# A change to a kernel

A Trainium2 kernel in Tile. Each change is traced through the code before it is run; then its result is given, and at the end why.

## The inputs

From the reference program:

~~~python
D_MODEL = 1024
BATCH = 1
SEQ = 512
DEPTH = 1
MEM_LEN = 256
MIX_WIDTH = D_MODEL
HGRN_WIDTH = MIX_WIDTH // 2
MLSTM_WIDTH = MIX_WIDTH - HGRN_WIDTH
HGRN_HEADS = 4
HGRN_HEAD_DIM = HGRN_WIDTH // HGRN_HEADS
MLSTM_HEADS = 4
MLSTM_HEAD_DIM = MLSTM_WIDTH // MLSTM_HEADS
CONV_WIDTH = 5
XATTN_HEADS = 4
XATTN_HEAD_DIM = D_MODEL // XATTN_HEADS
D_FF = 4 * D_MODEL
CHUNK = 64
NORM_EPS = 1e-6
MLSTM_FGATE_BIAS = 3.0
IN_SPLITS = (HGRN_WIDTH, HGRN_WIDTH, HGRN_WIDTH, HGRN_WIDTH, HGRN_WIDTH,
             MLSTM_WIDTH, MLSTM_WIDTH, MLSTM_WIDTH, MLSTM_WIDTH,
             MLSTM_HEADS, MLSTM_HEADS, MLSTM_HEADS, MLSTM_HEADS)
D_IN = 5 * HGRN_WIDTH + 4 * MLSTM_WIDTH + 4 * MLSTM_HEADS
kernel_name = "bidir_hgrn2_mlstm_hybrid_encoder"
_drawn_inputs = setup_inputs
def setup_inputs(seed: int = 0) -> dict:
    key = jax.random.key(seed)
    ks = jax.random.split(key, 20)
    def nrm(k, shape, scale):
        return jax.random.normal(k, shape, jnp.float32) * scale
    def gain(k, shape):
        return 1.0 + 0.05 * jax.random.normal(k, shape, jnp.float32)
    fgate_offset = jnp.concatenate([jnp.zeros((D_IN - 2 * MLSTM_HEADS,), jnp.float32),
                                    jnp.full((2 * MLSTM_HEADS,), MLSTM_FGATE_BIAS, jnp.float32)])
    return {
        "x": nrm(ks[0], (BATCH, SEQ, D_MODEL), 1.0),
        "mem": nrm(ks[1], (BATCH, MEM_LEN, D_MODEL), 1.0),
        "norm_mix": gain(ks[2], (DEPTH, D_MODEL)),
        "norm_xattn": gain(ks[3], (DEPTH, D_MODEL)),
        "norm_mem": gain(ks[4], (DEPTH, D_MODEL)),
        "norm_mlp": gain(ks[5], (DEPTH, D_MODEL)),
        "norm_final": gain(ks[6], (D_MODEL,)),
        "w_in": nrm(ks[7], (DEPTH, D_MODEL, D_IN), D_MODEL ** -0.5),
        "b_in": nrm(ks[8], (DEPTH, D_IN), 0.02) + fgate_offset,
        "hgrn_lb_logits": nrm(ks[9], (2, DEPTH, HGRN_WIDTH), 0.5),
        "hgrn_norm": gain(ks[10], (DEPTH, HGRN_WIDTH)),
        "mlstm_conv_w": nrm(ks[11], (DEPTH, CONV_WIDTH, 2 * MLSTM_WIDTH), CONV_WIDTH ** -0.5),
        "mlstm_conv_b": nrm(ks[12], (DEPTH, 2 * MLSTM_WIDTH), 0.02),
        "mlstm_norm": gain(ks[13], (DEPTH, MLSTM_WIDTH)),
        "w_out": nrm(ks[14], (DEPTH, MIX_WIDTH, D_MODEL), MIX_WIDTH ** -0.5),
        "w_xq": nrm(ks[15], (DEPTH, D_MODEL, D_MODEL), D_MODEL ** -0.5),
        "w_xkv": nrm(ks[16], (DEPTH, D_MODEL, 2 * D_MODEL), D_MODEL ** -0.5),
        "w_xo": nrm(ks[17], (DEPTH, D_MODEL, D_MODEL), D_MODEL ** -0.5),
        "w_up": nrm(ks[18], (DEPTH, D_MODEL, D_FF), D_MODEL ** -0.5),
        "w_down": nrm(ks[19], (DEPTH, D_FF, D_MODEL), D_FF ** -0.5),
    }
def setup_inputs(seed=0):
    import zlib
    import numpy as np
    out = dict(_drawn_inputs(seed))
    spreads = {}
    factors = {'norm_xattn': 8.0,
     'norm_mem': 8.0,
     'hgrn_norm': 2.713,
     'mlstm_conv_b': 8.0,
     'mlstm_norm': 3.136,
     'norm_mlp': 6.197}
    for name, (base, spread) in spreads.items():
        noise = np.random.default_rng([zlib.crc32(name.encode()), seed]).standard_normal(out[name].shape)
        drawn = base * np.exp(spread * noise) if base else spread * noise
        out[name] = __import__('jax').numpy.asarray(drawn.astype(out[name].dtype))
    for name, factor in factors.items():
        out[name] = (out[name] * factor).astype(out[name].dtype)
    return out
~~~

## The kernel

This version passes the check below. Parts that the changes do not touch are left out, as marked.

~~~python
from contextlib import ExitStack
from itertools import chain
import numpy as np
import concourse.bass as bass
import concourse.tile as tile
from concourse import mybir
from concourse._compat import with_exitstack
F32 = mybir.dt.float32
F32R = mybir.dt.float32r
U8 = mybir.dt.uint8
AF = mybir.ActivationFunctionType
ALU = mybir.AluOpType
AX = mybir.AxisListType
PSUM = bass.MemoryType.PSUM
P = 128
S = 512
D = 1024
M = 256
KT = D // P
# ... lines 20 to 34 left out
LEVELS = (1, 2, 4, 8, 16, 32, 64)
def _split_order():
# ... lines 37 to 40 left out
    seq = t("in", 0, 1536) + [("d", "gate", 0, 0)]
    for g in (0, 512, 1024, 2048):
        seq += d("in", g, 2)
    for g in (0, 512, 1024):
        seq += d("in", g + 256, 2)
    seq += d("in", 2304, 2) + d("in", 2560, 2) + d("in", 3072, 2)
    seq += t("in", 0, 3584) + d("in", 4096, 2) + d("in", 4352, 2)
    seq += d("in", 2816, 2) + d("in", 3328, 2)
    seq += d("kv", 0, 8) + t("kv", 0, 1024) + t("kv", 0, 1536)
    seq += t("out", 0, 0) + t("out", 0, 512)
    seq += d("xq", 0, 8)
    seq += t("xo", 0, 0) + t("xo", 4, 512, 2)
    for f in range(4):
        for g in range(2):
            seq += d("up", 1024 * f + 256 * g, 2) + d("up", 1024 * f + 512 + 256 * g, 2)
        seq += [("t", "down", 8 * f + 2 * g + k, 0) for g in range(2) for k in (0, 4)]
        seq += [("t", "down", 8 * f + 2 * g + 4, 512) for g in range(2)]
    seq += [("t", "down", 8 * f + 2 * g, 512) for f in range(4) for g in range(2)]
    seq += t("xo", 0, 512, 2)
    return seq
SEQ = _split_order()
SIDX = {key: i for i, key in enumerate(SEQ)}
NSTREAM = SIDX["d", "up", 0, 0]
@with_exitstack
def trunk(ctx: ExitStack, tc: tile.TileContext, x, mem, wpk, vec, cst, lmask, rmask, rows, out):
# ... lines 66 to 71 stand in the diff
    cnt = [0]
    def nm(s):
        cnt[0] += 1
        return f"{s}_{cnt[0]}"
    def T(tag, w, bufs, dt=F32):
        return (sb if w == 516 else big).tile([P, w], dt, tag=tag, name=nm(tag), bufs=bufs)
    def mmb():
        return psm.tile([P, 512], F32, tag="mm", name=nm("mm"))
    def smb():
        return pss.tile([P, 512], F32, tag="sm", name=nm("sm"))
    def tiny(w):
        return sb.tile([P, w], F32, tag=f"tiny{w}", name=nm("tiny"), bufs=2 if w == 8 else 6)
    def ap(t, off, *dims):
        a = t[:, :]
        return bass.AP(a.tensor, a.offset + off, [list(a.ap[0])] + [list(d) for d in dims])
    A16 = lambda: T("as", 2624, 2)
    A4 = lambda dt=F32: T("a4", 1024, 10, dt)
    T2 = lambda: T("t2", 516, 5)
    G4 = lambda dt=F32: T("gate", 1024, 2, dt)
    RG = lambda: T("rg", 1024, 1)
    VV = lambda: T("vv", 516, 8)
    XT = lambda: [T("xT", 4096, 2, F32R) for _ in range(2)]
    YT1 = lambda dt=F32R: T("yT", 1024, 8, dt)
# ... lines 95 to 102 stand in the diff
    xfull = [xin[t // 2][:, (t % 2) * 1280:(t % 2) * 1280 + 1025] for t in range(4)]
    xtile = [z[:, 0:1024] for z in xfull]
    misc = sb.tile([P, 64], F32, name="misc")
    nh = misc[:, 0:1]
    nh0 = misc[:, 1:2]
    ones = T2()
    gp.memset(ones[:, 0:P], 1.0)
    gp.memset(nh0, -0.5)
    for t in range(4):
        gp.memset(xfull[t][:, 1024:1025], float(np.sqrt(EPS * D)))
    nh_made = sc.activation(nh, nh0, AF.Copy)
    def behind(a, b):
        tc.add_manual_dep(a.ins, b.ins.name, mybir.DependencyInfo(mybir.DependencyClass.NoSync, mybir.DependencyReason.DATA),
                          reason="order of an engine")
# ... lines 117 to 120 left out
    behind(nc.scalar.dma_start(out=cs, in_=cst[:, 0:NC1]), row_load)
# ... lines 122 to 125 left out
    def keep_busy(n):
        for _ in range(n):
# ... lines 128 to 130 left out
    with tc.manual_schedule(engines={mybir.EngineType.PE}):
        keep_busy(6)
        spread(0)
        keep_busy(4)
    def small_setup():
# ... lines 136 to 145 stand in the diff
        sc.activation(le, le, AF.Exp)
        v.reciprocal(lr, le)
        v.tensor_tensor(out=le, in0=le, in1=lr, op=ALU.mult)
        v.tensor_tensor(out=lb[:, 0:8], in0=le, in1=le, op=ALU.subtract)
        v.tensor_scalar(out=lb[:, 8:16], in0=lb[:, 0:8], scalar1=-1.0, scalar2=1.0, op0=ALU.mult, op1=ALU.add)
# ... lines 151 to 153 left out
    selr = sb.tile([P, 8], F32R, name="selr")
    lb = misc[:, 10:26]
    negb = misc[:, 2:10]
    def rstd_of(ss, w, n):
# ... lines 158 to 160 left out
        gp.tensor_tensor(out=r, in0=ms, in1=nh.to_broadcast([P, w]), op=ALU.pow)
# ... lines 162 to 165 left out
    def tick():
        for _ in range(rate[0]):
            tick1()
    def tick1():
        if chains:
            turn[0] += 1
            g = chains[turn[0] % min(2, len(chains))]
            try:
                next(g)
# ... lines 175 to 183 left out
    def load(i):
        if i >= NSTREAM or i in st_tiles:
            return
        t = T("st", 1024, 3)
        nc.sync.dma_start(out=t, in_=wpk[i])
        st_tiles[i] = t
    def split(i):
# ... lines 191 to 194 left out
        hi, lo = T("wh", 1024, 3, F32R), T("wl", 1024, 3, F32R)
        made = split_out(hi, lo, s)
        hl_tiles[i] = (hi, lo)
        return made[1]
    def weights(key):
        i = SIDX[key]
        with (tc.high_priority() if i > 2 else ExitStack()):
# ... lines 202 to 208 stand in the diff
        pe.matmul(ps, lhsT=ah, rhs=bh, start=first, stop=False)
        pe.matmul(ps, lhsT=ah, rhs=bl, start=False, stop=False)
        pe.matmul(ps, lhsT=al, rhs=bh, start=False, stop=last)
    def xk(tiles, n=512):
        o = []
        for k in range(8):
            t = tiles[k // 4]
            b = (k % 4) * 2 * n
            o.append((t[:, b:b + n], t[:, b + n:b + 2 * n]))
        return o
    def proj_d(mat, c0, xs, n=512, count=2):
        for j in range(count):
# ... lines 221 to 227 left out
            yield ps
            tick()
    def proj_t(mat, k0, c0, xs, ntile=4, pre=None, late=False):
        acc = [mmb() for _ in range(ntile)]
        def part(t, q, w):
            for k in range(2):
                kk = 2 * q + k
                xh, xl = xs[kk][0][:, t * P:t * P + P], xs[kk][1][:, t * P:t * P + P]
                z = slice(k * 512, k * 512 + 512)
                mm3(acc[t], xh, xl, w[0][:, z], w[1][:, z], kk == 0, kk == 7)
        for q in range(2 if late else 3):
            w = weights(("t", mat, k0 + 2 * q, c0))
            for t in range(ntile):
                part(t, q, w)
                if t % 2 == 1:
                    tick()
        if pre is not None:
            pre()
        tail = [(q, weights(("t", mat, k0 + 2 * q, c0))) for q in range(2 if late else 3, 4)]
        for t in range(ntile):
            for q, w in tail:
                part(t, q, w)
            yield t, acc[t]
# ... lines 251 to 263 left out
    def x_stat(t):
        ss = tiny(1)
        if t == 0:
            s0, s1 = tiny(1), tiny(1)
            sc.activation(junk[:, 512:1025], xfull[t][:, 512:1025], AF.Square, scale=1.0 / 32, accum_out=s1)
            xg = xfull[t][:, 0:512]
            v.scalar_tensor_tensor(out=junk0[:, 0:512], in0=xg, scalar=1.0 / D, in1=xg, op0=ALU.mult, op1=ALU.mult, accum_out=s0)
            v.tensor_tensor(out=ss, in0=s0, in1=s1, op=ALU.add)
# ... lines 272 to 274 left out
        gp.tensor_tensor(out=rx[t], in0=ss, in1=nh, op=ALU.pow)
# ... lines 276 to 282 left out
    def x_split(t, g):
        p3 = tp[t, g][:, :].rearrange("p (k t) -> p k t", t=P)
        split_out(ap(xT[g], t * P, [1024, 4], [1, P]), ap(xT[g], 512 + t * P, [1024, 4], [1, P]), p3)
    acc_v = [mmb() for _ in range(4)]
# ... lines 287 to 341 left out
    def bias_row(i):
        b = T2()
        nc.sync.dma_start(out=b[:, 0:512], in_=rows[1 + i // 2:2 + i // 2, (i % 2) * 512:(i % 2) * 512 + 512].to_broadcast([P, 512]))
# ... lines 345 to 348 left out
    for t, ps in enumerate(acc_v):
# ... lines 350 to 352 left out
        vh.append(d)
    ys = [None] * 8
    def hgrn_evac(p, which, psums, st):
        for j, ps in psums:
            h = 2 * p + j
            if which == 0:
                sg = T2()
                bq = vc[:, V_Q + h:V_Q + h + 1]
                sc.activation(sg[:, 0:512], ps, AF.Sigmoid, bias=bq)
                qt = T2()
                v.scalar_tensor_tensor(out=qt[:, 0:512], in0=ps, scalar=bq, in1=sg[:, 0:512], op0=ALU.add, op1=ALU.mult)
                st[h] = {"q": qt}
            else:
                dr = which - 1
                s_ = st[h]
# ... lines 368 to 375 left out
                oml, lbc = lb[:, 8 + c:9 + c], lb[:, c:c + 1]
                v.tensor_scalar(out=sg, in0=sg, scalar1=oml, scalar2=lbc, op0=ALU.mult, op1=ALU.add)
                v.tensor_scalar(out=kk, in0=kk, scalar1=oml, scalar2=None, op0=ALU.mult)
    def hgrn_pair(p):
# ... lines 380 to 402 stand in the diff
                                tc.add_manual_dep(mm.ins, o.ins.name,
                                                  mybir.DependencyInfo(mybir.DependencyClass.NoSync, mybir.DependencyReason.DATA),
                                                  reason="both heads together")
        def kcomb(j, L):
            return sc.activation(kc[j].rearrange("p (b e j) -> p b e j", e=2, j=L),
# ... lines 408 to 439 stand in the diff
                for c in range(3):
# ... lines 441 to 448 stand in the diff
                ps = smb()
                for c in range(3):
                    z = slice(c * P, c * P + P)
                    pe.matmul(ps[:, z], lhsT=kT[j][dr][:, z], rhs=vh[dr + c][:, h * P:h * P + P], start=True, stop=True)
                c = 2 * dr
                sc.activation(St[j][dr][:, c * P:c * P + P], ps[:, c * P:c * P + P], AF.Copy)
                for n in range(2):
                    o, c = c, c + (-1 if dr else 1)
                    z = dr * 640 + c * P
                    v.scalar_tensor_tensor(out=St[j][dr][:, c * P:c * P + P], in0=St[j][dr][:, o * P:o * P + P], scalar=f[j][:, z:z + 1],
                                           in1=ps[:, c * P:c * P + P], op0=ALU.mult, op1=ALU.add)
            yield
        outs = []
        for j, h in enumerate(hs):
            ps = smb()
            for t in range(4):
                z = slice(t * P, t * P + P)
                terms = [(A[j][:, z], vh[t][:, h * P:h * P + P])]
                if t > 0:
                    terms.append((q2[j][:, 512 + t * P:640 + t * P], St[j][0][:, t * P - P:t * P]))
                if t < 3:
                    terms.append((q2[j][:, z], St[j][1][:, z]))
                for n, (a, b) in enumerate(terms):
                    pe.matmul(ps[:, z], lhsT=a, rhs=b, start=n == 0, stop=n == len(terms) - 1)
            o = T2()
            sc.activation(o[:, 0:512], ps, AF.Copy)
            outs.append(head_out(o, hst[h]["gate"], V_HN + h, h))
            next(outs[j])
            if j == 1:
                scored.add(p)
            yield
        for g in outs:
            yield from g
    def update(q2, k, f, L):
        nb = 512 // (2 * L)
        qa = ap(q2, 0, [512 + L, 2], [2 * L, nb], [1, L])
        ta = ap(f, 512 + L, [-(512 + L), 2], [2 * L, nb], [0, L])
        op = v.tensor_tensor(out=qa, in0=qa, in1=ta, op=ALU.mult)
        ka = ap(k, 0, [512 + L, 2], [2 * L, nb], [1, L])
        tb = ap(f, L, [512 - L, 2], [2 * L, nb], [0, L])
        v.tensor_tensor(out=ka, in0=ka, in1=tb, op=ALU.mult)
        fa = ap(f, 0, [512, 2], [2 * L, nb])
        fb = ap(f, L, [512, 2], [2 * L, nb])
        v.tensor_tensor(out=fa, in0=fa, in1=fb, op=ALU.mult)
        return [op]
    def head_out(o, gate, gcol, idx):
        junk = T2()
# ... lines 496 to 499 left out
        r, _ = rstd_of(ss, 4, P)
        v.tensor_tensor(out=o[:, 0:512].rearrange("p (t e) -> p t e", e=P),
                        in0=o[:, 0:512].rearrange("p (t e) -> p t e", e=P),
                        in1=r.unsqueeze(2).to_broadcast([P, 4, P]), op=ALU.mult)
        yield
        ps = smb()
# ... lines 506 to 510 left out
        split_out(ys[idx][0], ys[idx][1], gate)
        yield
# ... lines 513 to 516 left out
        ps = mmb()
# ... lines 518 to 524 left out
    def gates_chain():
        grow = ml["grow"]
        ps = smb()
        for t in range(4):
            pe.transpose(ps[:, t * P:t * P + P], grow[:, t * P:t * P + P], ident)
        gt = sb.tile([P, 64], F32, name="gt")
# ... lines 531 to 550 left out
        for _ in range(4):
            yield
# ... lines 553 to 555 left out
        for i, c in enumerate((C_INC, C_SUF, C_ISUF, C_PRE, C_ONE)):
            pe.matmul(pb[:, i * 32:i * 32 + 32], lhsT=tri[:, c:c + P], rhs=lf, start=True, stop=True)
        bd = sb.tile([P, 128], F32, name="bd")
# ... lines 559 to 562 left out
        for dr in range(2):
            v.tensor_tensor(out=bg(0, dr), in0=igd(dr), in1=pg(2 * dr, dr), op=ALU.subtract)
            v.tensor_tensor(out=bg(1, dr), in0=igd(dr), in1=pg(2 * dr + 1, dr), op=ALU.add)
        for dr in range(2):
# ... lines 567 to 569 left out
        yield
        lp = A4()
        gp.memset(lp[:, 0:512], 0.0)
        for dr in range(2):
            v.tensor_copy(ap(lp, dr * 32, [P, 4], [1, 4]), ap(lf, dr * 4, [8, 4], [1, 4]))
            v.tensor_copy(ap(lp, 64 + dr * 32, [P, 4], [1, 4]), igd(dr))
        ps = smb()
# ... lines 577 to 579 left out
        sc.activation(lrow[0:64, 0:512], ps[0:64, :], AF.Copy)
        sc.activation(grow[0:64, 0:512], ps[64:128, :], AF.Copy)
        rm = lp[:, 512:1024]
        nc.sync.dma_start(out=rm[0:64, 0:512], in_=rmask)
        yield
        fm = A4()
        Fr, mr = fm[:, 0:512], fm[:, 512:1024]
        gp.memset(Fr[0:64, 0:512], 0.0)
        gp.memset(mr[0:64, 0:512], 0.0)
        def rows_ap(t, dr):
# ... lines 590 to 592 left out
            return bass.AP(a.tensor, a.offset + 511, [list(a.ap[0]), [-1, 512]])
        for dr in range(2):
            v.tensor_tensor_scan(out=rows_ap(mr, dr), data0=rows_ap(lrow, dr), data1=rows_ap(grow, dr),
                                 initial=0.0, op0=ALU.add, op1=ALU.max)
        yield
        for dr in range(2):
            v.tensor_tensor_scan(out=rows_ap(Fr, dr), data0=rows_ap(rm, dr), data1=rows_ap(lrow, dr),
                                 initial=0.0, op0=ALU.mult, op1=ALU.add)
        yield
        ps = smb()
        for t in range(4):
            pe.transpose(ps[:, t * 64:t * 64 + 64], mr[0:64, t * P:t * P + P], ident[0:64, 0:64])
        em = sb.tile([P, 32], F32, name="em")
        sc.activation(em[:, :].rearrange("p (w g h) -> p w g h", g=2, h=4), ap(ps, 0, [64, 4], [32, 2], [1, 4]), AF.Exp, scale=-1.0)
        ml["em"] = em
        mc = sb.tile([P, 32], F32, name="mc")
        sc.activation(mc[:, :].rearrange("p (w g h) -> p w g h", g=2, h=4), ap(ps, 0, [64, 4], [32, 2], [1, 4]), AF.Copy)
        pm = smb()
        for dr in range(2):
# ... lines 612 to 616 left out
        for dr in range(2):
# ... lines 618 to 634 left out
        for t, ps in proj_t("in", 0, 3584, xs):
# ... lines 636 to 659 left out
    def mlstm_chain(h, gate):
        q, k = mq[h][:, 0:512], mq[h][:, 512:1024]
        St = A16()
# ... lines 663 to 665 left out
        kw = lambda dr: St[:, 1032 + dr * 388:1032 + dr * 388 + 384]
        cst_ = lambda c, dr: St[:, 1032 + dr * 388 + c * 129:1032 + dr * 388 + c * 129 + 129]
        for dr in range(2):
# ... lines 669 to 686 left out
        ps = smb()
# ... lines 688 to 690 left out
        for dr in range(2):
# ... lines 692 to 694 left out
        for dr in range(2):
# ... lines 696 to 698 left out
        for dr in range(2):
# ... lines 700 to 702 left out
        for dr in range(2):
# ... lines 704 to 744 left out
        for j, ps in enumerate(proj_d("in", c0, xs)):
# ... lines 746 to 782 left out
    for t in range(2):
# ... lines 784 to 791 left out
        r, _ = rstd_of(ss, 1, D)
# ... lines 793 to 798 left out
    for k in range(8):
        ps = smb()
# ... lines 801 to 803 left out
        hi, lo = ms[k]
# ... lines 805 to 808 left out
    kT = [A4(F32R) for _ in range(4)]
    for i in range(4):
        for j, ps in enumerate(proj_d("kv", 256 * i, ms, 256)):
            split_out(kT[i][:, j * 512:j * 512 + 256], kT[i][:, j * 512 + 256:j * 512 + 512], ps[:, :256])
    mvx = {}
    for c in range(2):
        for t, ps in proj_t("kv", 0, 1024 + 512 * c, ms, 2):
            d = A4(F32R)
            split_out(d[:, 0:512], d[:, 512:1024], ps)
# ... lines 818 to 827 left out
    def stats(ssum, t, c):
        junk = T2()
        return sc.activation(junk[:, 0:512], xr[t, c], AF.Square, accum_out=ssum[:, 2 * t + c:2 * t + c + 1])
    def proj_res(mat, k0, src, tgt, st, pre=None, late=False):
        for c in range(2):
            for t, ps in proj_t(mat, k0, 512 * c, src, pre=pre if c == 0 else None, late=late and c == 0):
                v.tensor_tensor(out=xr[t, c], in0=ps, in1=xr[t, c], op=ALU.add)
                stats(st, t, c)
                transp(tgt, t, c)
    def transp(tgt, t, c):
        dst, gcol = tgt
        ps = smb()
        for k in range(4):
            pe.transpose(ps[:, k * P:k * P + P], xr[t, c][:, k * P:k * P + P], ident)
        for k in range(4):
            g = vc[:, gcol + 4 * c + k:gcol + 4 * c + k + 1]
            hi = dst[c][:, k * 1024 + t * P:k * 1024 + t * P + P]
            lo = dst[c][:, k * 1024 + 512 + t * P:k * 1024 + 512 + t * P + P]
            sc.activation(hi, ps[:, k * P:k * P + P], AF.Copy, scale=g)
            v.scalar_tensor_tensor(out=lo, in0=ps[:, k * P:k * P + P], scalar=g, in1=hi.bitcast(F32), op0=ALU.mult, op1=ALU.subtract)
    def rstd_tok(st, n=1.0):
        s4 = tiny(4)
        v.tensor_tensor(out=s4[:, :].unsqueeze(2), in0=ap(st, 0, [2, 4], [1, 1]), in1=ap(st, 1, [2, 4], [1, 1]), op=ALU.add)
        ms_ = tiny(4)
        v.tensor_scalar(out=ms_, in0=s4, scalar1=1.0 / D, scalar2=EPS, op0=ALU.mult, op1=ALU.add)
# ... lines 853 to 859 left out
    gp.tensor_tensor(out=esc[:, 0:4], in0=ms1, in1=nh.to_broadcast([P, 4]), op=ALU.pow)
# ... lines 861 to 864 left out
    def xattn_chain(h):
        sp = [smb(), smb()]
        for t in range(4):
            ps = sp[t // 2][:, (t % 2) * 256:(t % 2) * 256 + 256]
            for j in range(2):
                qh, ql = qd[h][j][:, t * P:t * P + P], qd[h][j][:, 512 + t * P:512 + t * P + P]
                kh, kl = kT[h][:, j * 512:j * 512 + 256], kT[h][:, j * 512 + 256:j * 512 + 512]
                mm3(ps, qh, ql, kh, kl, j == 0, j == 1)
        mx, sm, rs = tiny(4), tiny(4), tiny(4)
        prs = []
        for u in range(2):
            v.tensor_reduce(out=mx[:, 2 * u:2 * u + 2], in_=sp[u][:, :].rearrange("p (t k) -> p t k", k=256), op=ALU.max, axis=AX.X)
            v.tensor_tensor(out=mx[:, 2 * u:2 * u + 2], in0=mx[:, 2 * u:2 * u + 2], in1=esc[:, 4 + 2 * u:6 + 2 * u], op=ALU.mult)
            pr = T2()
# ... lines 879 to 886 left out
            prs.append(pr)
        yield
# ... lines 889 to 894 left out
        for j in range(2):
            split_out(pT[:, j * 1024:j * 1024 + 512], pT[:, j * 1024 + 512:j * 1024 + 1024], pp[j])
        yield
        for j in range(2):
# ... lines 899 to 905 left out
            split_out(d[:, 0:512], d[:, 512:1024], ps)
# ... lines 907 to 910 left out
            sa = T2()[:, 0:512]
            if h < 2:
# ... lines 913 to 915 left out
                sc.activation(o, ps, AF.Copy)
                v.tensor_tensor(out=sa[:, 0:256], in0=o[:, 0:256], in1=o[:, 256:512], op=ALU.subtract)
                split_out(y1, z1, sa[:, 0:256])
                sta_o[2 * h + j]["P7"] = (y1, z1)
# ... lines 920 to 924 left out
            s4 = T2()[:, 0:256]
# ... lines 926 to 928 left out
            split_out(ya[:, 0:512], ya[:, 512:1024], sa)
            split_out(y1, z1, s4)
            e["P5"], e["P6"] = [(ya[:, u:u + 256], ya[:, 512 + u:768 + u]) for u in (0, 256)]
            e["P3"] = (y1, z1)
            for u, nme in enumerate(("P2", "P4")):
                e[nme] = (d[:, u * 256:u * 256 + 256], d[:, 512 + u * 256:768 + u * 256])
    of, one = {}, {}
    sta_o = [{} for _ in range(4)]
    JOBS = [(p, g) for p in ("P1", "P7", "P2", "P5", "P6", "P3", "P4") for g in range(2)]
    jobs_hl, sums, q_made = {}, {}, [None]
    def block(f, g, kh, c):
        return SIDX["t", "down" if f >= 0 else "xo", max(f, 0) * 8 + 2 * g + 4 * kh, 512 * c]
    def sum_loads(nme):
        if nme == "T3":
            t2 = [G4()[:, :] for _ in range(2)]
        else:
            t = A16()
            t2 = [t[:, g * 1024:g * 1024 + 1024] for g in range(2)]
        for i, b in enumerate(((0, 1), (1, 1)) if nme == "T3" else ((0, 1), (0, 0))):
            for g in range(2):
                sums[nme, g] = t2[g]
                add_block(t2[g], block(-1, g, *b), i > 0)
    def add_block(dst, idx, accumulate=True):
        kw = dict(accum_op=ALU.add) if accumulate else {}
        return gp.dma_start(out=dst, in_=wpk[idx], **kw)
    PLAIN = {"P1": (0, 0), "P2": (1, 0), "P3": (1, 1)}
    SUMS = {"P6": "T3", "P5": "U", "P7": "T3", "P4": "T3"}
    def job(n):
# ... lines 957 to 959 left out
        if p in PLAIN:
            i = block(-1, g, *PLAIN[p])
            split(i)
            return hl_tiles[i]
        if n not in jobs_hl:
            s_ = sums[SUMS[p], g]
            hi, lo = T("wh", 1024, 3, F32R), T("wl", 1024, 3, F32R)
            made = split_out(hi, lo, s_)
            if n == 2:
                for a, b in zip(made, q_made[0]):
                    behind(a, b)
            jobs_hl[n] = (hi, lo)
            if p == "P7":
                add_block(s_, block(-1, g, 0, 0))
            if p == "P6":
                add_block(s_, block(-1, g, 1, 0))
        return jobs_hl[n]
# ... lines 977 to 1036 stand in the diff
    INTO = {True: INTO, False: {**INTO, "P6": [(2, 1, -1), (0, 1, -1)], "P7": [(2, 1, -1), (2, 0, 1)]}}
    LAST = {True: {("P2", 0, 0), ("P3", 0, 1), ("P4", 2, 0), ("P7", 2, 1)}, False: {("P2", 0, 0), ("P3", 0, 1), ("P4", 2, 0), ("P6", 2, 1)}}
    def by_blocks(st, sta, banks, done, ready=None, after=None):
        mlp = st >= 0
        user = {"P1": 0, "P2": 1, "P5": 2, "P6": 0, "P3": 2, "P7": 0 if mlp else 3, "P4": 0}
        opens = {"P1", "P2", "P5"} if mlp else {"P1", "P2", "P5", "P7"}
        jobs = MORDER[st] if mlp else JOBS
        held = {}
        def product(p, g, u, w, first, end):
            for k in range(2):
# ... lines 1047 to 1049 left out
                fl = dict(skip_group_check=True)
# ... lines 1051 to 1054 left out
            if after is not None:
                after()
        def ahead(n):
            if mlp:
                return mahead(len(JOBS) * st + n)
            with tc.high_priority():
                for m in range(n, n + 3):
                    job(m)
                i = max(hl_tiles)
                for m in range(i + 1, i + 4):
                    load(m)
# ... lines 1066 to 1074 stand in the diff
                done(t0 + u, c, held[user[p]][u], sign, (p, t0, c) in LAST[mlp])
        n = 0
        while n < len(jobs):
            p, g = jobs[n]
            if ready is not None:
# ... lines 1080 to 1082 left out
            if p == "P4":
# ... lines 1084 to 1097 left out
    for h in range(4):
# ... lines 1099 to 1101 left out
        for ps in proj_d("xq", 256 * h, x2):
            d = YT1()
            q_made[0] = split_out(d[:, 0:512], d[:, 512:1024], ps)
            qd[h].append(d)
        chains.append(xattn_chain(h))
    st2 = misc[:, 34:42]
    x3T = XT()
    def heads_in(p, g):
        if (p, g) in (("P1", 1), ("P7", 1), ("P2", 0)):
# ... lines 1111 to 1113 left out
        if (p, g) == ("P5", 0):
            drain()
    later = []
    def after_product():
        for w in list(later):
# ... lines 1119 to 1122 left out
    fx, rt, sraw = {}, {}, [None]
    def add_out(t, c, ps, sign, last):
# ... lines 1125 to 1132 left out
        if (t, c) == (2, 0):
            turn_x2[0] = [smb(), smb()]
            later.append([1, lambda: flip(turn_x2[0], (2,), 0)])
        elif (t, c) == (3, 0):
            later.append([0, lambda: flip(turn_x2[0], (3,), 0)])
            later.append([1, lambda: norm_half(1)])
        elif t % 2:
            later.append([0 if (t, c) == (1, 1) else 3, lambda: flip([smb(), smb()], (t - 1, t), c)])
            if (t, c) == (1, 1):
                later.append([1, lambda: norm_half(0)])
    turn_x2 = [None]
    def flip(banks, ts, c):
        for i, ps in enumerate(banks):
# ... lines 1146 to 1153 left out
        with (tc.high_priority() if (t, c) == (3, 0) else ExitStack()):
            for kk in range(4):
                sc.activation(fx[t // 2, c][:, kk * 256:kk * 256 + 256], banks[kk // 2][:, (kk % 2) * 256:(kk % 2) * 256 + 256], AF.Copy,
# ... lines 1157 to 1162 left out
    def rstd_half(u):
        s2_, m2_ = tiny(2), tiny(2)
        a = ap(st2, 4 * u, [2, 2], [1, 1])
        b = ap(st2, 4 * u + 1, [2, 2], [1, 1])
# ... lines 1167 to 1177 stand in the diff
        v.tensor_tensor(out=z.rearrange("p (k t) -> p k t", t=256), in0=z.rearrange("p (k t) -> p k t", t=256),
                        in1=r.unsqueeze(1).to_broadcast([P, 2, 256]), op=ALU.mult)
    def part_split(p, x, h):
        z = slice(h * 512, h * 512 + 512)
        split_out(xf[p][0][:, z], xf[p][1][:, z], x[:, z])
    def norm_half(u):
        ps = smb()
        for t in range(2):
            pe.transpose(ps[:, t * P:t * P + P], rt[u][:, t:t + 1].to_broadcast([P, P]), ident)
        with tc.high_priority():
            sc.activation(rrow[:, u * 256:u * 256 + 256], ps[:, 0:256], AF.Copy)
            for p, x in ((("P1", fx[0, 0]), ("P2", fx[0, 1])) if u == 0 else (("P5", sraw[0]),)):
# ... lines 1190 to 1198 left out
        split_out(*xf["P3"], x3_)
        split_out(*xf["P6"], d)
# ... lines 1201 to 1203 left out
        split_out(*xf["P7"], x1)
        for h in range(2):
            times_r(x4, 1, h)
        split_out(*xf["P4"], x4)
    for p in range(4):
        sta_o[p]["P1"] = tuple(t[:, 0:256] for t in os_[p])
    ctx.enter_context(tc.manual_schedule(engines={mybir.EngineType.PE}))
    xf = {}
    for i, p in enumerate(("P1", "P2", "P5", "P4")):
        xf[p] = [x3T[i // 2][:, (i % 2) * 2048 + z:(i % 2) * 2048 + z + 1024] for z in (0, 1024)]
    for p in ("P3", "P6", "P7"):
# ... lines 1215 to 1220 stand in the diff
        (nc.scalar if t == 3 else nc.sync).dma_start(out=out[t * P:t * P + P, first * 512:first * 512 + 512], in_=xr[t, first])
        z = xr[t, o]
        ends[t][0] = v.scalar_tensor_tensor(out=z, in0=z, scalar=r, in1=gfin[:, o * 512:o * 512 + 512], op0=ALU.mult, op1=ALU.mult)
        nc.sync.dma_start(out=out[t * P:t * P + P, o * 512:o * 512 + 512], in_=z)
    st3 = misc[:, 42:50]
    pieces, half, ends, s_last = {}, {}, {}, [None]
    def add_to(t, c, ps, sign, fin=False):
# ... lines 1228 to 1232 left out
        if t == 3 and t in pieces:
            behind(s_last[0], added)
            behind(ends[2][1], squared)
        if t not in pieces:
            pieces[t] = c
            half[t] = tiny(1)
            v.tensor_scalar(out=half[t], in0=st3[:, 2 * t + c:2 * t + c + 1], scalar1=1.0 / D, scalar2=EPS, op0=ALU.mult, op1=ALU.add)
# ... lines 1240 to 1242 left out
        s_last[0] = v.tensor_scalar(out=s1, in0=st3[:, 2 * t + c:2 * t + c + 1], scalar1=1.0 / D, scalar2=half[t], op0=ALU.mult, op1=ALU.add)
        if t == 3:
            behind(ends[2][0], s_last[0])
        gp.tensor_tensor(out=r, in0=s1, in1=nh, op=ALU.pow)
        finish(t, r, pieces[t])
    gfin = None
    def up(st):
        A, B, C, y, forms = {}, {}, {}, {}, {}
        fl = dict(skip_group_check=True)
        def square(t, src):
            sc.activation(t, src, AF.Relu)
            sc.activation(t, t, AF.Square)
        def form(p, g, src, buf):
            t = buf(F32R)
            split_out(t[:, 0:512], t[:, 512:1024], src)
            forms[p, g] = t
        def first(g):
            v.tensor_tensor(out=y[3, g], in0=y[2, g], in1=y[3, g], op=ALU.subtract)
            form("P5", g, y[3, g], A4)
        def second(g):
            v.tensor_tensor(out=y[3, g], in0=y[3, g], in1=y[0, g], op=ALU.subtract)
            form("P6", g, y[3, g], A4)
# ... lines 1265 to 1267 left out
        def fourth(g):
            v.tensor_tensor(out=y[0, g], in0=y[0, g], in1=y[2, g], op=ALU.subtract)
            form("P7", g, y[0, g], A4)
        yt = lambda dt: YT1(dt)
        for n, (p, g) in enumerate(MORDER[st]):
            hi, lo = mahead(len(JOBS) * st + n)
            if p == "P1":
                A[g] = smb()
            if p == "P2":
                B[g] = mmb()
            if p == "P5":
                C[g] = mmb()
            ps = B[g] if p == "P2" else C[g] if p in ("P5", "P3") else A[g]
            xh, xl = xf[p]
            for k in range(2):
                o = ps[:, k * 256:k * 256 + 256]
                for kt in range(4):
                    z = slice(k * 512 + kt * P, k * 512 + kt * P + P)
                    m = slice(kt * 256, kt * 256 + 256)
                    new = k == kt == 0 and p in ("P1", "P2", "P5")
                    pe.matmul(o, lhsT=hi[:, z], rhs=xh[:, m], start=new, stop=False, **fl)
                    pe.matmul(o, lhsT=hi[:, z], rhs=xl[:, m], start=False, stop=False, **fl)
                    pe.matmul(o, lhsT=lo[:, z], rhs=xh[:, m], start=False, stop=kt == 3, **fl)
                after_product()
            if p == "P1":
                y[0, g] = msum[g][:, 2048:2560]
                sc.activation(y[0, g], ps, AF.Copy)
# ... lines 1295 to 1298 left out
            elif p == "P5":
                y[3, g] = T2()[:, 0:512]
                sc.activation(y[3, g], ps, AF.Copy)
            elif p == "P6":
                y[1, g] = rrow[:, (1 - g) * 512:(1 - g) * 512 + 512]
                sc.activation(y[1, g], ps, AF.Copy)
            if p in ("P3", "P6") and {("P3", g), ("P6", g)} <= set(MORDER[st][:n + 1]):
# ... lines 1306 to 1309 left out
            if p == "P7":
                v.tensor_tensor(out=y[3, g], in0=y[3, g], in1=ps, op=ALU.subtract)
                square(y[3, g], y[3, g])
                form("P4", g, y[3, g], A4)
            elif p == "P4":
                y[2, g] = T2()[:, 0:512]
# ... lines 1316 to 1321 left out
        sta = [{} for _ in range(4)]
# ... lines 1323 to 1327 left out
        def ready(p, g):
            for at, fn in ((("P5", 0), second), (("P2", 0), third), (("P6", 0), fourth)):
# ... lines 1330 to 1335 left out
    for f in range(4):
        sta, ready = up(2 * f)
        if f == 3:
            gfin = RG()
            nc.sync.dma_start(out=gfin, in_=rows[3:4, :].to_broadcast([P, D]))
        by_blocks(2 * f + 1, sta, (sm2, mm2, sm2), lambda t, c, ps, sign, last: add_to(t, c, ps, sign, f == 3 and last), ready)
def _consts():
# ... lines 1343 to 1355 left out
    lmask = np.zeros((P, len(LEVELS) * P), np.float32)
    for n, L in enumerate(LEVELS):
        lmask[:, n * P:n * P + P] = (tau // (2 * L) == s // (2 * L)) & (tau // L != s // L)
# ... lines 1359 to 1362 left out
def kernel(**inputs):
# ... lines 1364 to 1368 left out
    mats = {"in": g["w_in"][0], "kv": g["w_xkv"][0], "out": g["w_out"][0], "xq": g["w_xq"][0],
            "xo": g["w_xo"][0], "up": g["w_up"][0], "down": g["w_down"][0]}
    b_in = g["b_in"][0]
    wg = np.zeros((D, P), f32)
# ... lines 1373 to 1377 left out
    wpk = np.empty((len(SEQ), P, 1024), f32)
    for i, (kind, m, k0, c0) in enumerate(SEQ):
        W = mats[m]
        if kind == "d":
            wpk[i] = W[:, c0:c0 + P].reshape(8, P, P).transpose(1, 0, 2).reshape(P, 1024)
        else:
            wpk[i] = W[k0 * P:k0 * P + 256, c0:c0 + 512].reshape(2, P, 512).transpose(1, 0, 2).reshape(P, 1024)
# ... lines 1385 to 1412 left out
    for name, a in (("x", x), ("mem", mem), ("wpk", wpk), ("vec", vec), ("cst", cst),
# ... lines 1414 to 1416 left out
        args.append(nc.dram_tensor(f"in_{name}", a.shape, mybir.dt.from_np(a.dtype), kind="ExternalInput").ap())
# ... lines 1418 to 1422 left out
~~~

## The check

Each version is built for the chip and then run in the instruction-level simulator with its race detector on. The run must end, and the outputs must be finite and agree with the reference within bounds. A version can fail by a data race, a semaphore race, a deadlock, NaN or inf, wrong values, a read of memory that it has not written, or a refusal by the build. The simulator fills memory that was never written with NaN and refuses most reads of bytes that still belong to an earlier tile. Tile gives a tile its slot at its first write; tiles of one tag take their slots in the order in which the code first writes them, while other ready work may be reordered; a deadlock over slots is found when the kernel is built.

## Change 1, to the kernel above

~~~diff
--- before.py
+++ after.py
@@ -66,6 +66,7 @@
     nc = tc.nc
     big = ctx.enter_context(tc.tile_pool(name="big", bufs=1))
     sb = ctx.enter_context(tc.tile_pool(name="sb", bufs=1))
+    hbm = ctx.enter_context(tc.tile_pool(name="hbm", bufs=1, space=bass.MemoryType.DRAM))
     psm = ctx.enter_context(tc.tile_pool(name="psm", bufs=4, space=PSUM))
     pss = ctx.enter_context(tc.tile_pool(name="pss", bufs=4, space=PSUM))
     v, sc, gp, pe = nc.vector, nc.scalar, nc.gpsimd, nc.tensor
@@ -95,8 +96,8 @@
     hl = lambda t: (t[:, 0:512], t[:, 512:1024])
     cs = sb.tile([P, NC1], F32, name="cs")
     vc = sb.tile([P, NV], F32, name="vc")
-    NLV = len(LEVELS) - 1
-    lm = sb.tile([P, NLV * 64], U8, name="lm")
+    NLV = len(LEVELS) - 2
+    lm = sb.tile([P, NLV * 32], U8, name="lm")
     ident = cs[:, C_ID:C_ID + P]
     grow1 = RG()
     xin = [A16(), A16()]
@@ -136,10 +137,10 @@
         lmf = A4()
         nc.sync.dma_start(out=vc, in_=vec)
         nc.sync.dma_start(out=lmf[:, 0:len(LEVELS) * P], in_=lmask)
-        for j in range(2):
-            a = lmf[64 * j:64 * j + 64, 64 * j:NLV * P]
-            v.tensor_copy(lm[64 * j:64 * j + 64, :].rearrange("p (l t) -> p l t", t=64),
-                          bass.AP(a.tensor, a.offset, [list(a.ap[0]), [P, NLV], [1, 64]]))
+        for j in range(4):
+            a = lmf[32 * j:32 * j + 32, 32 * j:NLV * P]
+            v.tensor_copy(lm[32 * j:32 * j + 32, :].rearrange("p (l t) -> p l t", t=32),
+                          bass.AP(a.tensor, a.offset, [list(a.ap[0]), [P, NLV], [1, 32]]))
         le, lr = tiny(8), tiny(8)
         lg = vc[:, V_LB:V_LB + 8]
         v.tensor_tensor(out=le, in0=lg, in1=lg, op=ALU.subtract)
@@ -202,7 +203,45 @@
             for n in range(i, i + 3):
                 split(n)
             load(i + 3)
+        if i > 3:
+            next(form_steps, None)
         return hl_tiles[i]
+    mforms = {}
+    def mblock(st, g, kh, c):
+        f = st // 2
+        if st % 2:
+            return wpk[SIDX["t", "down", f * 8 + 2 * g + 4 * kh, 512 * c]]
+        i = SIDX["d", "up", 0, 1024 * f + 512 * c + 256 * g]
+        return wpk[i:i + 2, :, kh * 512:kh * 512 + 512].rearrange("n p c -> p n c")
+    def mfill(eng, dst, st, g, b, accumulate=False):
+        kw = dict(accum_op=ALU.add) if accumulate else {}
+        if st % 2 == 0:
+            dst = dst.rearrange("p (n c) -> p n c", n=2)
+        return eng.dma_start(out=dst, in_=mblock(st, g, *b), **kw)
+    def make_forms():
+        def steps(st):
+            f = {}
+            for g in range(2):
+                for p in ("P5", "P7", "P6", "P4"):
+                    f[p, g] = mforms[st, p, g] = hbm.tile([P, 1024], F32, tag=f"f{st}{p}{g}", name=f"form_{st}_{p}_{g}")
+            for g in range(2):
+                for p in ("P5", "P7"):
+                    yield lambda: mfill(nc.sync, f[p, g][:, :], st, g, (0, 1))
+            for g in range(2):
+                yield lambda: mfill(gp, f["P5", g][:, :], st, g, (0, 0), True)
+                yield lambda: mfill(gp, f["P7", g][:, :], st, g, (1, 1), True)
+            for src, dst, b in (("P7", "P6", (0, 0)), ("P6", "P4", (1, 0))):
+                for g in range(2):
+                    yield lambda: nc.sync.dma_start(out=f[dst, g][:, :], in_=f[src, g][:, :])
+                for g in range(2):
+                    yield lambda: mfill(gp, f[dst, g][:, :], st, g, b, True)
+        for s0 in range(0, 8, 2):
+            for a, b in zip(steps(s0), steps(s0 + 1)):
+                a()
+                yield
+                b()
+                yield
+    form_steps = make_forms()
     def split_out(dst_hi, dst_lo, src):
         return sc.activation(dst_hi, src, AF.Copy), v.tensor_tensor(out=dst_lo, in0=src, in1=dst_hi.bitcast(F32), op=ALU.subtract)
     def mm3(ps, ah, al, bh, bl, first, last):
@@ -380,23 +419,24 @@
         hs = (2 * p, 2 * p + 1)
         q, f, k = [[hst[h][n] for h in hs] for n in ("q", "f", "k")]
         q2 = [A4(), A4()]
-        A = [A16(), A16()]
-        D = A[0][:, 2048:2560]
-        kc = [A[1][:, 2048:2560], T2()[:, 0:512]]
+        w0, w1 = A16(), A16()
+        A = [w0[:, 0:512], w0[:, 512:1024]]
+        D = w1[:, 2048:2304]
+        kc = [w1[:, 1536:2048], T2()[:, 0:512]]
         ready = [None, None]
         for j in range(2):
             v.tensor_tensor(out=q2[j][:, 0:512], in0=q[j][:, 0:512], in1=f[j][:, 512:1024], op=ALU.mult)
             v.tensor_tensor(out=q2[j][:, 512:1024], in0=q[j][:, 0:512], in1=f[j][:, 0:512], op=ALU.mult)
             v.tensor_tensor(out=kc[j], in0=k[j][:, 0:512], in1=k[j][:, 512:1024], op=ALU.add)
-        def part(t, off, step, i):
-            a = t[64 * i:64 * i + 64, off:off + 64]
-            return bass.AP(a.tensor, a.offset, [list(a.ap[0]), [step, 4], [1, 64]])
-        def scores(ps, rhs):
+        def part(t, off, step, i, b):
+            a = t[b * i:b * i + b, off:off + b]
+            return bass.AP(a.tensor, a.offset, [list(a.ap[0]), [step, 8], [1, b]])
+        def scores(ps, rhs, b=32):
             for j in range(2):
                 for w in range(4):
-                    for i in range(2):
-                        z = j * 256 + w * 64
-                        mm = pe.matmul(ps[64 * i:64 * i + 64, z:z + 64], lhsT=kc[j][:, w * P + 64 * i:w * P + 64 * i + 64],
+                    for i in range(P // b):
+                        z = (j * 4 + w) * b
+                        mm = pe.matmul(ps[b * i:b * i + b, z:z + b], lhsT=kc[j][:, w * P + b * i:w * P + b * i + b],
                                        rhs=rhs(j, w * P, i), start=True, stop=True)
                         if ready[1] is not None and j == w == i == 0:
                             for o in ready[1]:
@@ -408,32 +448,33 @@
                                  ap(k[j], 0, [2 * L, 512 // (2 * L)], [512 + L, 2], [1, L]), AF.Copy)
         yield
         ps = smb()
-        scores(ps, lambda j, o, i: q[j][:, o + 64 * i:o + 64 * i + 64])
-        sc.activation(D, ps, AF.Copy)
+        scores(ps, lambda j, o, i: q[j][:, o + 32 * i:o + 32 * i + 32])
+        sc.activation(D, ps[:, 0:256], AF.Copy)
         for j in range(2):
             ready[j] = [kcomb(j, 1)]
         yield
         for li, L in enumerate(LEVELS):
             ps = smb()
-            if L < 64:
-                scores(ps, lambda j, o, i: ap(q2[j], o + 64 * i, [2 * L, 64 // (2 * L)], [512 + L, 2], [1, L]))
+            if L < 32:
+                scores(ps, lambda j, o, i: ap(q2[j], o + 32 * i, [2 * L, 32 // (2 * L)], [512 + L, 2], [1, L]))
             else:
-                scores(ps, lambda j, o, i: q2[j][:, o + (1 - i) * 576:o + (1 - i) * 576 + 64])
+                scores(ps, lambda j, o, i: q2[j][:, o + (i ^ 1) * L + (512 if i % 2 == 0 else 0):o + (i ^ 1) * L + (512 if i % 2 == 0 else 0) + L], L)
             for j in range(2):
                 ready[j] = update(q2[j], k[j], f[j], L)
                 if L < 64:
                     ready[j].append(kcomb(j, 2 * L))
-            if L < 64:
-                v.copy_predicated(D.rearrange("p (w t) -> p w t", t=64), lm[:, li * 64:li * 64 + 64].unsqueeze(1).to_broadcast([P, 8, 64]),
-                                  ps[:, :].rearrange("p (w t) -> p w t", t=64))
+            if L < 32:
+                v.copy_predicated(D.rearrange("p (w t) -> p w t", t=32), lm[:, li * 32:li * 32 + 32].unsqueeze(1).to_broadcast([P, 8, 32]),
+                                  ps[:, 0:256].rearrange("p (w t) -> p w t", t=32))
             else:
-                for j in range(2):
-                    for i in range(2):
-                        sc.activation(part(A[j], 64 * (1 - i), P, i), part(ps, j * 256, 64, i), AF.Copy)
+                for i in range(P // L):
+                    sc.activation(part(w0, L * (i ^ 1), P, i, L), part(ps, 0, L, i, L), AF.Copy)
             for _ in range(pace[0]):
                 yield
-        kT = [[A[j][:, 512 + dr * 384:896 + dr * 384] for dr in range(2)] for j in range(2)]
-        St = [[A[j][:, 1280 + dr * 384:1664 + dr * 384] for dr in range(2)] for j in range(2)]
+        kT = [[z[:, o + dr * 384:o + 384 + dr * 384] for dr in range(2)] for z, o in ((w0, 1024), (w1, 0))]
+        St = [[z[:, o + dr * 384:o + 384 + dr * 384] for dr in range(2)] for z, o in ((w0, 1792), (w1, 768))]
+        for i in range(4):
+            sc.activation(part(w0, 32 * i, P, i, 32), part(D, 0, 32, i, 32), AF.Copy)
         for j in range(2):
             for dr in range(2):
                 ps = smb()
@@ -441,8 +482,6 @@
                     z = dr * 640 + c * P
                     pe.transpose(ps[:, c * P:c * P + P], k[j][:, z:z + P], ident)
                 sc.activation(kT[j][dr], ps[:, 0:384], AF.Copy)
-            for i in range(2):
-                sc.activation(part(A[j], 64 * i, P, i), part(D, j * 256, 64, i), AF.Copy)
             yield
         for j, h in enumerate(hs):
             for dr in range(2):
@@ -977,60 +1016,34 @@
     two = lambda *ps: [(p, g) for p in ps for g in range(2)]
     seq = lambda s: [("P" + w[0], "ab".index(w[1])) for w in s.split()]
     MORDER = [seq("1a 2a 1b 2b 5a 5b 3a 6a 3b 7a 6b 4a 7b 4b")] + [two("P1", "P5", "P2", "P6", "P3", "P7", "P4"),
-              seq("1a 2a 5a 3a 5b 1b 6a 2b 7a 6b 4a 3b 7b 4b")] * 4
+              seq("1a 2a 5a 1b 3a 5b 6a 2b 7a 6b 4a 3b 7b 4b")] * 4
     MJ = [(st, p, g) for st in range(8) for p, g in MORDER[st]]
     mst, mhl, msum = {}, {}, []
-    def mblock(st, g, kh, c):
-        f = st // 2
-        if st % 2:
-            return wpk[block(f, g, kh, c)]
-        i = SIDX["d", "up", 0, 1024 * f + 512 * c + 256 * g]
-        return wpk[i:i + 2, :, kh * 512:kh * 512 + 512].rearrange("n p c -> p n c")
-    def mfill(eng, dst, st, g, b, accumulate=False):
-        kw = dict(accum_op=ALU.add) if accumulate else {}
-        if st % 2 == 0:
-            dst = dst.rearrange("p (n c) -> p n c", n=2)
-        return eng.dma_start(out=dst, in_=mblock(st, g, *b), **kw)
-    def chain_buf(st, g):
-        return msum[st % 2][:, g * 1024:g * 1024 + 1024]
-    def pair_buf(st, g):
-        return chain_buf(st + 1, g)
-    def sum_start(st, pair, gs, after=None):
-        if st < 8:
-            for i, b in enumerate(((0, 1), (1, 1) if pair else (0, 0))):
-                for g in gs:
-                    o = mfill(gp, (pair_buf if pair else chain_buf)(st, g), st, g, b, i > 0)
-                    if after is not None:
-                        behind(o, after)
     def mload(n):
-        if n < len(MJ) and n not in mst and MJ[n][1] in PLAIN:
+        if n < len(MJ) and n not in mst:
             st, p, g = MJ[n]
             mst[n] = T("st", 1024, 3)
-            mfill(nc.sync, mst[n][:, :], st, g, PLAIN[p])
+            if p in PLAIN:
+                mfill(nc.sync, mst[n][:, :], st, g, PLAIN[p])
+            else:
+                nc.sync.dma_start(out=mst[n], in_=mforms[st, p, g][:, :])
     def msplit(n):
         if n >= len(MJ):
             return
         if n not in mhl:
-            st, p, g = MJ[n]
             mload(n)
-            src = mst[n][:, :] if p in PLAIN else (pair_buf if p == "P7" else chain_buf)(st, g)
             hi, lo = T("wh", 1024, 3, F32R), T("wl", 1024, 3, F32R)
-            split_out(hi, lo, src)
+            split_out(hi, lo, mst[n])
             mhl[n] = (hi, lo)
-            if p == "P5":
-                adds.append(mfill(gp, src, st, g, (1, 1), True))
-            if p == "P6":
-                mfill(gp, src, st, g, (1, 0), True)
-            if p in ("P7", "P4"):
-                sum_start(st + 1, p == "P4", (g,))
         return mhl[n]
-    adds = []
     def mahead(n):
         with tc.high_priority():
             for m in range(n, n + 3):
                 msplit(m)
             for m in range(n + 3, n + 7):
                 mload(m)
+        if n % 2:
+            next(form_steps, None)
         return mhl[n]
     INTO = {"P1": [(0, 0, 1)], "P2": [(0, 0, 1)], "P5": [(2, 1, 1)], "P6": [(0, 1, -1)], "P3": [(0, 1, 1)], "P7": [(2, 1, -1)],
             "P4": [(2, 0, 1)]}
@@ -1066,9 +1079,6 @@
                 for m in range(n + 3 - len(JOBS), n + 7 - len(JOBS)):
                     if m >= 0:
                         mload(m)
-            if n == 5:
-                msum.extend([A16(), A16()])
-                sum_start(0, False, (0, 1))
             return job(n)
         def finished(p, u):
             for t0, c, sign in INTO[mlp][p]:
@@ -1167,11 +1177,7 @@
         v.tensor_tensor(out=s2_[:, :].unsqueeze(2), in0=a, in1=b, op=ALU.add)
         v.tensor_scalar(out=m2_, in0=s2_, scalar1=1.0 / D, scalar2=EPS, op0=ALU.mult, op1=ALU.add)
         rt[u] = tiny(2)
-        pw = gp.tensor_tensor(out=rt[u], in0=m2_, in1=nh.to_broadcast([P, 2]), op=ALU.pow)
-        for a in adds:
-            behind(a, pw)
-        if u == 1:
-            sum_start(0, True, (0, 1), pw)
+        gp.tensor_tensor(out=rt[u], in0=m2_, in1=nh.to_broadcast([P, 2]), op=ALU.pow)
     def times_r(x, u, h):
         z = x[:, h * 512:h * 512 + 512]
         r = rrow[:, u * 256:u * 256 + 256]
@@ -1215,6 +1221,7 @@
         xf[p] = [YT1()[:, :], YT1()[:, :]]
     rrow = RG()
     by_blocks(-1, sta_o, (mm2, mm2, sm2, sm2), add_out, heads_in, after_product)
+    msum.extend([A16(), A16()])
     def finish(t, r, first):
         o = 1 - first
         ends[t] = [None, sc.activation(xr[t, first], xr[t, first], AF.Copy, scale=r)]
~~~

### Trace

1. Hunks in order.
 - Adds DRAM pool `hbm`.
 - Mask `lm` becomes `[P, 5*32]` U8 (was `[P, 6*64]`).
 - `small_setup` fills it with four 32-partition copies instead of two of 64.
 - `weights` gains `next(form_steps, None)` for `i > 3`. `mblock`/`mfill` move up. `make_forms` builds summed weight blocks in DRAM tiles, tags `f{st}{p}{g}`.
 - `hgrn_pair`: A16 tiles become `w0`, `w1`; scores use 32-wide blocks; `D` is 256 wide; level 32 gets its own block path; `kT`, `St` move.
 - `MORDER` changes for even stages ≥ 2. `chain_buf`, `pair_buf`, `sum_start`, `adds` go. `mload` reads `mforms`. `mahead` advances `form_steps` on odd `n`.
 - `msum.extend` moves after `by_blocks(-1, ...)`; the `pw` ordering edges go.

2. Mask copy. For j=3, `lmf[96:128, 96:640]` with steps `[128,5],[1,32]` ends at 96+512+32 = 640, exactly the slice end. Levels 1..16 use li 0..4, and 5*32 = 160 columns exist. This closes.

3. Do the 32-wide scores stay in bounds and legal? `z = (j*4+w)*32` runs 0..224, so 256 columns in one bank; output partitions start at 0/32/64/96, the column-tile positions the Trainium skill lists for TensorE. Level 64 gives z up to 448+64 = 512. Each matmul is a lone start/stop group, so clearing accumulation bits loses no sum.

4. Does every block of A get filled? Keys in block i: `D` goes to column 32*i, level 32 to 32*(i^1), level 64 to 64*(i^1). For i=0: columns 0-31, 32-63, 64-127. All 128 are covered. The level 64 rhs for i=0 is `o+64+512`, the old `o+576`; for i=1 it is `o`. Both match the old expression.

5. Overlap inside the tiles: `w0` holds A 0-1024, kT 1024-1792, St 1792-2560. `w1` holds kT 0-768, St 768-1536, kc 1536-2048, D 2048-2304. Both fit 2624, disjoint.

6. `w0` is now first written at level 32, long after `w1`. Can another chain take its "as" slot between? Previously such a chain, starting while a pair held both slots, would block on its A16 write; an `sm` write depending on it would then hold up the pair's later `sm` tiles. That makes such an interleaving unlikely. The start gating near `scored` is in lines left out, so this stays a small residual risk.

7. Sums in `make_forms`. P5 = (0,1)+(0,0); P7 = (0,1)+(1,1); P6 = P7+(0,0); P4 = P6+(1,0). The removed chain gave P5, then +(1,1), then +(1,0), and P7 as the pair sum: identical. The lambdas bind late, but each runs while its generator is suspended at that yield, so `p`, `g`, `dst`, `b` are right. Accumulates go on `gp`, which the Trainium skill requires (SWDGE only). The plain fill before each accumulate touches the same DRAM tile, so Tile orders them by semaphore, as the Trainium skill demands for an accumulate beside another access.

8. Is every form written in the code before `mload` reads it? Steps per stage: 4 plain fills, 4 accumulates, then 2*(2 copies + 2 accumulates) = 16. Two stages interleave to 32; four pairs make 128 steps. In a pair, the even stage's step k is local step 2k-1.

9. Advances by `weights`. Each key covers 128 columns' worth: "in" 36 plus gate 1, "kv" 16, "out" 8, "xq" 8, total 69. Keys 0..3 do not advance, which leaves 65, one call per key as `proj_t` prints it (`proj_d`'s body is left out). "xo" goes through `job` and `split`, and `ahead` outside the MLP does not advance. So about 65 steps precede the MLP: stages 0..3 complete, plus one step.

10. Advances by `mahead`: one per odd `n`, after that call's loads. Over 112 jobs that gives 56, total 65+56 = 121. This is below 128, so the last steps would never run. When do the loads run short?

11. First trip: stage 0's P5a (job 4) loads in the cross-attention tail; its sum was finished by local step 9. Closed. Stage 4 (steps 65-96): P5a is job 58, loaded at n=52 after 26 odd advances, 91 steps; needs 64+9 = 73. P4a is job 66, loaded at n=60: 95 steps, needs 64+29 = 93. P4b is job 69, loaded at n=63 before its advance: 96 steps, needs 95. All hold.

12. Stage 6 (steps 97-128, jobs 84..97). P5a is job 86, loaded at n=80: 65+40 = 105, needs 96+9 = 105. It just holds. P5b is job 89, loaded at n=83: 65+41 = 106, needs 96+13 = 109. The plain fill (local 5) is there, the accumulate of (0,0) is not: a wrong weight sum.

13. P6a is job 90, loaded at n=84: 65+42 = 107 steps. Its first write, the copy from P7, is k=9, local 17, step 113. `mforms[6, "P6", 0]` exists as a name since step 97, but nothing has written it. `nc.sync.dma_start(out=mst[n], in_=mforms[st, p, g][:, :])` reads an unwritten DRAM tile. P4a (job 94, n=88) has 109 steps against a copy at local 25, step 121: also unwritten.

14. Could extra calls close the gap? The first unwritten read needs six more advances, and P4b's finished sum needs 127 at n=91, that is 82 calls before the MLP instead of 65. The P4 branch of `by_blocks` is left out and may call `ahead` again, but a few repeats per odd stage would not supply seventeen. No printed line drains `form_steps`.

15. Moved `msum.extend`: the tiles are now only scratch for `y[0, g]`, written by `sc.activation(y[0, g], ps, AF.Copy)` before use. The removed `behind(a, pw)` edges ordered accumulates that no longer exist. `rt[u]` keeps its data dependency.

16. Ranking: P5b's partial sum is issued first but would show only in the output comparison. The read of stage 6's unwritten P6 form should be met first, as a read of never-written memory; a build refusal or wrong values are the alternatives. The forecast is a failure of kind G, unless the hidden lines advance the generator more often than the keys suggest.

Verdict before the run: it reads memory that it has not written, or goes out of bounds (chance of passing: 14 in 100).

### Result

The version produced NaN or inf.

~~~text
NonfiniteError: form_6_P6_0_6990 has 131072 nan elements, 100%
~~~

## Trying a fix

Steps 12 to 14 found this fault: `form_6_P6_0`, 100% of its 131072 elements NaN, is stage 6's P6a form, loaded before the copy at step 113. A repair can supply earlier advances; dropping `if n % 2:` in `mahead` does so at the counter itself.

~~~diff
--- before.py
+++ after.py
@@ -1043,6 +1043,5 @@
             for m in range(n + 3, n + 7):
                 mload(m)
-        if n % 2:
-            next(form_steps, None)
+        next(form_steps, None)
         return mhl[n]
     INTO = {"P1": [(0, 0, 1)], "P2": [(0, 0, 1)], "P5": [(2, 1, 1)], "P6": [(0, 1, -1)], "P3": [(0, 1, 1)], "P7": [(2, 1, -1)],
~~~

With about 65 steps before the MLP, one advance per job reaches 128 near n=62. Stage 6 first loads a form at n=80, so P5b, P6 and P4 are all complete, and stages 4 and 5 only gain margin. Each form is a DRAM tile of its own, so earlier writes reuse nothing. Remaining risks are a semaphore race from denser DMAs and a fault in the new scores that the NaN hid. Chance of passing: 80 in 100.

The patched version passed the check.

The run confirms that with one advance per `mahead` call no form is read before its write; it was not run on a chip. The patch cures the fault: 65 + 84 exceeds 128 at n=84. It gives up the slower spacing of the form DMAs over the MLP. The 65 rests partly on left-out lines. Draining `form_steps` after `by_blocks(-1, ...)` would be another place.

## Why change 1 failed

Tile orders accesses in the order traced: it cannot make a load wait for a write that the generator has not yet issued. Before the change one function kept that order from stage 1 on: `msplit` read the sum and then issued the next add into it, and started the next stage's sum by `sum_start(st + 1, p == "P4", (g,))`, so no count of calls was needed there.

A chip would be harmed: by the code, the load would take whatever bytes the DRAM held, and use them as weights (not run).

The trace in hindsight. The forecast named the right fault, a read of memory never written; the check reported it as NaN. Step 13 decided it, and its 107 against 113 recounts correctly. Step 9's "Each key covers 128 columns' worth" holds as an amount: a "t" key packs 256 rows by 512 columns, as many elements as the 1024 rows by 128 columns of a "d" key; the counts 69 and 65 stand.

Step 12's `P5b` shortage (106 against 109) follows from the same count and is absent from the patched version, where by that count all 128 steps are issued before n=83. By that count the `P7b` form of stage 6 falls short too, 110 against 111 at n=90, and the trace does not list it. The failing run shows neither of these two: three more advances from left-out lines would have closed the first, and one the second.

Steps 6, 9 and 14 rested on left-out lines. The result settles step 14's doubt: hidden calls did not supply the six advances that the first unwritten read lacked. Step 6's risk did not come about either: a deadlock over slots is found when the kernel is built, and this version was built and run; the patched version keeps those lines.

To carry over. When a generator that issues writes is advanced from inside other calls, count the advances up to each read, at the last stage as well as the first, and compare them with the step that issues the write.
